# A change to a kernel

A Trainium2 kernel in Tile for eight cores. Each change is traced through the code before it is run; then its result is given, and at the end why.

## The inputs

From the reference program:

~~~python
D_MODEL = 1024
BATCH = 1
SEQ = 1024
DEPTH = 2
GRID_W = 64
D_MIX = 1024
EPS = 1e-6
POOL_WIDTH = 256
POOL_WINDOWS = (2, 4, 8, 16)
POOL_GROUPS = 4
POOL_GDIM = POOL_WIDTH // POOL_GROUPS
ATTN_HEADS = 8
ATTN_KV_HEADS = 2
HEAD_DIM = 64
ATTN_GROUP = ATTN_HEADS // ATTN_KV_HEADS
ATTN_WIDTH = ATTN_HEADS * HEAD_DIM
KV_WIDTH = ATTN_KV_HEADS * HEAD_DIM
Q_BLOCK = 128
ROPE_THETA = 10000.0
GDN_HEADS = 4
GDN_DK = 64
GDN_DV = 64
GDN_QK_WIDTH = GDN_HEADS * GDN_DK
GDN_WIDTH = GDN_HEADS * GDN_DV
GDN_CONV = 5
GDN_CHUNK = 64
N_DIR = 2
D_FF = 2816
FFN_CONV = 3
IN_SIZES = (POOL_WIDTH, ATTN_WIDTH, KV_WIDTH, KV_WIDTH, GDN_QK_WIDTH, GDN_QK_WIDTH, GDN_WIDTH, GDN_WIDTH, N_DIR * GDN_HEADS, N_DIR * GDN_HEADS)
D_IN = sum(IN_SIZES)
kernel_name = "hybrid_pool_gqa_gdn_encoder"
_drawn_inputs = setup_float32
def setup_float32(seed: int = 0) -> dict:
    key = jax.random.key(0)
    ks = jax.random.split(key, 20)
    f32 = jnp.float32
    nrm = lambda k, shape, scale: jax.random.normal(k, shape, f32) * scale
    x = jax.random.normal(ks[0], (BATCH, SEQ, D_MODEL), f32)
    pre_mix_norm = 1.0 + nrm(ks[1], (DEPTH, D_MODEL), 0.02)
    post_mix_norm = 1.0 + nrm(ks[2], (DEPTH, D_MODEL), 0.02)
    pre_ffn_norm = 1.0 + nrm(ks[3], (DEPTH, D_MODEL), 0.02)
    post_ffn_norm = 1.0 + nrm(ks[4], (DEPTH, D_MODEL), 0.02)
    w_in = nrm(ks[5], (DEPTH, D_MODEL, D_IN), D_MODEL ** -0.5)
    pool_w = nrm(ks[6], (DEPTH, POOL_GROUPS, POOL_GDIM, POOL_GDIM), POOL_GDIM ** -0.5)
    pool_scale = 1.0 + nrm(ks[7], (DEPTH, POOL_WIDTH), 0.1)
    q_norm = 1.0 + nrm(ks[8], (DEPTH, HEAD_DIM), 0.02)
    k_norm = 1.0 + nrm(ks[9], (DEPTH, HEAD_DIM), 0.02)
    gdn_conv = nrm(ks[10], (DEPTH, GDN_CONV, 2 * GDN_QK_WIDTH + GDN_WIDTH), GDN_CONV ** -0.5)
    gdn_a_log = jnp.log(jax.random.uniform(ks[11], (DEPTH, N_DIR, GDN_HEADS), f32, 1.0, 16.0))
    dt = jnp.exp(jax.random.uniform(ks[12], (DEPTH, N_DIR, GDN_HEADS), f32, jnp.log(0.001), jnp.log(0.1)))
    gdn_dt_bias = dt + jnp.log(-jnp.expm1(-dt))
    gdn_norm = 1.0 + nrm(ks[13], (DEPTH, GDN_DV), 0.02)
    w_out = nrm(ks[14], (DEPTH, D_MIX, D_MODEL), D_MIX ** -0.5)
    w_up = nrm(ks[15], (DEPTH, D_MODEL, 2 * D_FF), D_MODEL ** -0.5)
    ffn_conv = nrm(ks[16], (DEPTH, FFN_CONV, 2 * D_FF), FFN_CONV ** -0.5)
    w_down = nrm(ks[17], (DEPTH, D_FF, D_MODEL), D_FF ** -0.5)
    return {"x": x, "pre_mix_norm": pre_mix_norm, "post_mix_norm": post_mix_norm, "pre_ffn_norm": pre_ffn_norm, "post_ffn_norm": post_ffn_norm, "w_in": w_in, "pool_w": pool_w, "pool_scale": pool_scale, "q_norm": q_norm, "k_norm": k_norm, "gdn_conv": gdn_conv, "gdn_a_log": gdn_a_log, "gdn_dt_bias": gdn_dt_bias, "gdn_norm": gdn_norm, "w_out": w_out, "w_up": w_up, "ffn_conv": ffn_conv, "w_down": w_down}
def setup_float32(seed=0):
    import zlib
    import numpy as np
    out = dict(_drawn_inputs(seed))
    spreads = {}
    factors = {'post_ffn_norm': 3.478, 'q_norm': 8.0, 'k_norm': 8.0, 'gdn_norm': 4.722}
    for name, (base, spread) in spreads.items():
        noise = np.random.default_rng([zlib.crc32(name.encode()), seed]).standard_normal(out[name].shape)
        drawn = base * np.exp(spread * noise) if base else spread * noise
        out[name] = __import__('jax').numpy.asarray(drawn.astype(out[name].dtype))
    for name, factor in factors.items():
        out[name] = (out[name] * factor).astype(out[name].dtype)
    return out
def setup_inputs():
    return {k: jnp.asarray(v).astype(jnp.bfloat16) for k, v in setup_float32(0).items()}
~~~

## The kernel

This version passes the check below. Parts that the changes do not touch are left out, as marked.

~~~python
import numpy as np
import ml_dtypes
import concourse.bass as bass
from concourse import mybir
A = mybir.AluOpType
F = mybir.ActivationFunctionType
AX = mybir.AxisListType
BF = mybir.dt.bfloat16
F32 = mybir.dt.float32
I32 = mybir.dt.int32
GRP = [list(range(8))]
ALL = ("core_a", "core_b", "hbm")
NEG = -30000.0
def input_shard_spec():
    return {
        "x": (None, ALL, None),
        "w_down": (None, ALL, None),
        "pool_w": (None, ("core_a", "core_b"), None, "hbm"),
        "pool_scale": (None, ALL),
    }
def _bf(a):
    return np.ascontiguousarray(a, dtype=np.float32).astype(ml_dtypes.bfloat16)
def _consts():
    i = np.arange(128)
    eye = np.eye(128)
# ... lines 26 to 31 left out
    for lev in range(7):
# ... lines 33 to 35 left out
        m = ((i[:, None] // (2 * n)) == b[None, :]) & (((i[:, None] // n) % 2) == 0)
        lv.append(-m.astype(np.float32))
    i2 = np.stack([i < 64, i >= 64], 1).astype(np.float32)
    cst = np.concatenate([eye, anti, le, gt, neg_strict, neg_incl_t, np.ones((128, 128)), i2] + lv, 1)
    t = np.arange(1024)
    pos = np.stack([t // 64, t % 64], -1).astype(np.float32)
# ... lines 42 to 44 left out
    C = np.stack([c, c], 2).reshape(1024, 64)
# ... lines 46 to 48 left out
    for core in range(8):
        w = (2, 4, 8, 16)[core // 2]
        def full(tile):
            out = np.zeros((3, 128, 128), np.float32)
            for tt in range(128):
                g = tile * 128 + tt
                lo, hi = max(g - w // 2, 0), min(g - w // 2 + w, 1024)
                for src in range(lo, hi):
                    r = src - (tile - 1) * 128
                    out[r // 128, r % 128, tt] += 1.0 / (hi - lo)
                out[1, tt, tt] -= 1.0
            return out
# ... lines 61 to 67 left out
def kernel(tc, ins, outs):
    nc = tc.nc
    V, S, G, T = nc.vector, nc.scalar, nc.gpsimd, nc.tensor
# ... lines 71 to 77 left out
    rope_d = nc.inline_tensor(rope_np, name="rope_tab")
    bands_d = nc.inline_tensor(bands_np, name="bands_tab")
    from contextlib import ExitStack
    with ExitStack() as es:
        cp = es.enter_context(tc.sbuf_pool(name="cp", bufs=1))
        wp = es.enter_context(tc.sbuf_pool(name="wp", bufs=1))
        cur = []
        def push(name):
            st = ExitStack()
            cur.append((st, st.enter_context(tc.sbuf_pool(name=name, bufs=1))))
        def pop():
            cur.pop()[0].close()
        TAGS = {"S": 1, "B": 3, "T": 2, "G": 1, "U": 3, "E": 2}
        pcur = []
        def ppush(name):
            st = ExitStack()
            pcur.append((st, st.enter_context(tc.psum_pool(name=name, bufs=1))))
        def ppop():
            pcur.pop()[0].close()
        def ps2(tag, name, dt=F32):
            return pcur[-1][1].tile([128, 1024 if dt == F32 else 2048], dt, tag=tag, bufs=TAGS[tag], name=name)
        def ps1(tag, name, dt=F32):
            return pcur[-1][1].tile([128, 512 if dt == F32 else 1024], dt, tag=tag, bufs=TAGS[tag], name=name)
        def sb(name, shape, dt=BF, bufs=None, pool=-1):
            p = cur[pool][1]
            if bufs:
                return p.tile(shape, dt, name=name, bufs=bufs)
            return p.tile(shape, dt, name=name)
        def mm(o, l, r, start=True, stop=True):
            T.matmul(o, l, r, start=start, stop=stop)
        gate = []
        def ld(**kw):
            i = nc.sync.dma_start(**kw)
            if gate:
                tc.add_manual_dep(i.ins, gate[-1].ins.name, mybir.DependencyInfo(mybir.DependencyClass.Sync, mybir.DependencyReason.DATA), reason="load order")
            return i
        h = cp.tile([128, 1024], F32, name="h")
        x_in = cp.tile([128, 1024], BF, name="x_in")
        ld(out=x_in[:], in_=ins["x"][0, :, :])
        cst = cp.tile([128, cst_np.shape[1]], BF, name="cst")
        eye, anti, LE, GT, NST, NIT, ONE = [cst[:, k * 128:(k + 1) * 128] for k in range(7)]
        SEL = cst[:, 896:898]
        lvm = [cst[:, 898 + 64 * k:898 + 64 * (k + 1)] for k in range(7)]
        W, P, wbc = {}, {}, {}
        def bcast_row(name, ap_row, n, pool=None, tag=None):
            t = cp.tile([128, n], BF, name=name, tag=tag or name)
            ld(out=t[:], in_=ap_row.broadcast_to([128, n]))
            return t
        def load_norm(l, nm):
            wbc[nm, l] = bcast_row(f"{nm}{l}", ins[nm][l:l + 1, :], 1024, tag=nm)
        win_groups = ((1024, 1536), (1536, 2064), (256, 768), (768, 1024), (0, 256))
        def load_win(l, groups=win_groups):
            if ("in", l) not in W:
                W["in", l] = wp.tile([128, 8, 2064], BF, name="w_in")
            src = ins["w_in"][l].rearrange("(k p) f -> p k f", p=128)
            for a, b in groups:
                ld(out=W["in", l][:, :, a:b], in_=src[:, :, a:b])
        def load_wout(l):
            w = wp.tile([128, 8, 1024], BF, name="w_out")
            src = ins["w_out"][l].rearrange("(k p) f -> p k f", p=128)
            for k in range(0, 8, 2):
                ld(out=w[:, k:k + 2, :], in_=src[:, k:k + 2, :])
            W["out", l] = w
        def load_up(l):
            w = wp.tile([128, 8, 2, 352], BF, name="w_up")
            for gv in range(2):
                src = ins["w_up"][l, :, bass.ds(pid * 352 + gv * 2816, 352)].rearrange("(k p) f -> p k f", p=128)
                ld(out=w[:, :, gv, :], in_=src)
            W["up", l] = w
        def load_down(l):
            w = wp.tile([128, 3, 1024], BF, name="w_down")
            ld(out=w[:, 0:2, :], in_=ins["w_down"][l, 0:256, :].rearrange("(k p) f -> p k f", p=128))
            ld(out=w[0:96, 2, :], in_=ins["w_down"][l, 256:352, :])
            W["down", l] = w
# ... lines 152 to 156 left out
        def load_small_a(l):
            P["alog", l] = bcast_row(f"alog{l}", ins["gdn_a_log"][l:l + 1].rearrange("o d h -> o (d h)"), 8)
            P["dtb", l] = bcast_row(f"dtb{l}", ins["gdn_dt_bias"][l:l + 1].rearrange("o d h -> o (d h)"), 8)
            cw = cp.tile([128, 2, 5], BF, name=f"cw{l}")
            ld(out=cw[0:64, 0, :], in_=gc[l, :, bass.ds(h64, 64)].rearrange("k p -> p k"))
            ld(out=cw[64:128, 0, :], in_=gc[l, :, bass.ds(h64 + 256, 64)].rearrange("k p -> p k"))
            ld(out=cw[0:64, 1, :], in_=gc[l, :, bass.ds(h64 + 512, 64)].rearrange("k p -> p k"))
            ld(out=cw[64:128, 1, :], in_=gc[l, :, bass.ds(h64, 64)].rearrange("k p -> p k"))
            P["cw", l] = cw
        def load_small_b(l):
            for nm, n in (("q_norm", 64), ("k_norm", 64), ("gdn_norm", 64)):
                P[nm, l] = bcast_row(f"{nm}{l}", ins[nm][l:l + 1, :], n)
        def load_small_c(l):
            P["psc", l] = bcast_row(f"psc{l}", ins["pool_scale"][l:l + 1, :], 32)
            pw = cp.tile([64, 32], BF, name=f"pw{l}")
            ld(out=pw[:], in_=ins["pool_w"][l, 0, :, :])
            P["pw", l] = pw
        def load_small_d(l):
            fc = cp.tile([128, 3, 2, 3], BF, name=f"fc{l}")
            for gv in range(2):
                for j, n in ((0, 128), (1, 128), (2, 96)):
                    ld(out=fc[0:n, j, gv, :], in_=ins["ffn_conv"][l, :, bass.ds(pid * 352 + (gv * 2816 + j * 128), n)].rearrange("k p -> p k"))
            P["fcb", l] = fc
        load_small_a(0)
        load_win(0, win_groups[1:2])
        rope = cp.tile([128, 2, 64], F32, name="rope")
# ... lines 183 to 186 left out
        bands = cp.tile([128, 5, 128], BF, name="bands")
        ld(out=bands[:].rearrange("p a b -> p (a b)"), in_=bands_d[bass.ds(pid, 1), :, :].rearrange("o p f -> p (o f)"))
        def tables_a(l):
            na = cp.tile([128, 8], F32, name=f"na{l}")
            S.activation(na[:], P["alog", l][:], F.Exp)
            V.tensor_scalar(out=na[:], in0=na[:], scalar1=-1.0, scalar2=None, op0=A.mult)
            P["na", l] = na
        def tables_b(l):
            tb = cp.tile([128, 2, 10, 64], F32, name=f"rt{l}", tag="rt")
            for nm, h0, nh, sc in (("q_norm", 0, 8, 0.125), ("k_norm", 8, 2, 1.0)):
                nw = P[nm, l]
                V.scalar_tensor_tensor(out=tb[:, 0, h0], in0=rope[:, 0, :], scalar=sc, in1=nw[:], op0=A.mult, op1=A.mult)
                o4 = tb[:, 1, h0].rearrange("p (a t f) -> p a t f", a=2, t=2)
                r4 = rope[:, 1, :].rearrange("p (a t f) -> p a t f", a=2, t=2)
                n4 = nw[:].rearrange("p (a t f) -> p a t f", a=2, t=2)
                for t in range(2):
                    V.scalar_tensor_tensor(out=o4[:, :, t, :], in0=r4[:, :, t, :], scalar=sc, in1=n4[:, :, 1 - t, :], op0=A.mult, op1=A.mult)
                for i_ in range(2):
                    G.tensor_copy(tb[:, i_, h0 + 1:h0 + nh], tb[:, i_, h0:h0 + 1].broadcast_to([128, nh - 1, 64]))
            P["rt", l] = tb
        def tables_c(l):
            cwf = cp.tile([128, 2, 5], F32, name=f"cwf{l}")
# ... lines 209 to 211 left out
            dg = cp.tile([128, 2, 5, 128], BF, name=f"dg{l}", tag="dg")
            for j in range(2):
                for t in range(5):
                    V.tensor_scalar(out=dg[:, j, t, :], in0=eye, scalar1=cwf[:, j, t:t + 1], scalar2=None, op0=A.mult)
            P["dg", l] = dg
            gn = cp.tile([128, 64], F32, name=f"gn{l}")
            V.tensor_scalar(out=gn[:], in0=P["gdn_norm", l][:], scalar1=0.5, scalar2=None, op0=A.mult)
            P["gn", l] = gn
        def tables_d(l):
            f32c = cp.tile([128, 3, 2, 3], F32, name=f"fcf{l}")
            G.tensor_copy(f32c[:, 0:2], P["fcb", l][:, 0:2])
            G.tensor_copy(f32c[0:96, 2], P["fcb", l][0:96, 2])
            P["fc", l] = f32c
        QF = []
        for lev in range(7):
            q = cp.tile([128, 8, 128], BF, name=f"qf{lev}")
            QF.append(q)
        V.tensor_copy(h[:, 0:512], x_in[:, 0:512])
        S.activation(h[:, 512:1024], x_in[:, 512:1024], F.Copy)
        tables_a(0)
        order = es.enter_context(tc.manual_schedule(engines={mybir.EngineType.Pool}))
        def rsqrt(name, ss, n, scale, eps):
            x, i_, y, a_ = [sb(k + name, [128, n], d) for k, d in (("nx", F32), ("ni", I32), ("ny", F32), ("na_", F32))]
            V.tensor_scalar(out=x[:], in0=ss, scalar1=scale, scalar2=eps, op0=A.mult, op1=A.add)
            V.tensor_scalar(out=i_[:], in0=x[:].bitcast(I32), scalar1=1, scalar2=None, op0=A.logical_shift_right)
            V.tensor_scalar(out=y[:].bitcast(I32), in0=i_[:], scalar1=-1.0, scalar2=float(0x5F3759DF), op0=A.mult, op1=A.add)
# ... lines 238 to 246 left out
            return y
        def row_rstd(name, halves):
            ss = sb("ss_" + name, [128, 2], F32)
            for i_, src in enumerate(halves):
                junk = sb("junk", [128, 512], BF)
                S.activation(junk[:], src, F.Square, accum_out=ss[:, i_:i_ + 1])
            st = sb("st_" + name, [128, 1], F32)
            V.tensor_tensor(out=st[:], in0=ss[:, 0:1], in1=ss[:, 1:2], op=A.add)
            return rsqrt(name, st[:], 1, 1.0 / 1024, 1e-6)
        def transp(dst_ps, src, ident=None):
            n = src.shape[0]
            T.transpose(dst_ps, src, eye[0:n, 0:n] if ident is None else ident)
        def odd(ap, n):
            return ap.rearrange("p e (b t n) -> p (e b) t n", t=2, n=n)[:, :, 1, :]
        def even(ap, n):
            return ap.rearrange("p e (b t n) -> p (e b) t n", t=2, n=n)[:, :, 0, :]
        HV = (slice(0, 512), slice(512, 1024))
        for l in range(2):
            win = W["in", l]
            ppush("pmx")
            push("mix")
            push("p2")
            push("p1")
            hi, lo, hw = sb("xhi", [128, 1024]), sb("xlo", [128, 1024]), sb("hw", [128, 1024], F32)
            xT, xTl = sb("xT", [128, 8, 128]), sb("xTl", [128, 8, 128])
            wn = wbc["pre_mix_norm", l]
            sb2 = lambda *a, **k: sb(*a, pool=1, **k)
            U_, T_ = [sb2(f"U{g}", [128, 4, 128]) for g in range(2)], [sb2(f"T{g}", [128, 4, 128]) for g in range(2)]
            for i_, c in enumerate(HV):
                V.tensor_tensor(out=hi[:, c], in0=h[:, c], in1=wn[:, c], op=A.mult)
                G.tensor_tensor(out=hw[:, c], in0=h[:, c], in1=wn[:, c], op=A.mult)
                G.tensor_tensor(out=lo[:, c], in0=hw[:, c], in1=hi[:, c], op=A.subtract)
            for g in range(2):
                G.tensor_copy(U_[g][:], eye[:, None, :].broadcast_to([128, 4, 128]))
                G.tensor_copy(T_[g][:], eye[:, None, :].broadcast_to([128, 4, 128]))
            rs = row_rstd("a", [h[:, c] for c in HV])
            for src, dst, tg in ((hi, xT, "B"), (lo, xTl, "G")):
                for hf in range(2):
                    p = ps1(tg, "ptx", BF)
                    for k in range(4):
                        transp(p[:, k * 128:(k + 1) * 128], src[:, (hf * 4 + k) * 128:(hf * 4 + k + 1) * 128])
                    o = dst[:, hf * 4:hf * 4 + 4].rearrange("p a b -> p (a b)")
                    if tg == "B" and hf == 0:
                        V.tensor_copy(o, p[:, 0:512])
                    else:
                        S.activation(o, p[:, 0:512], F.Copy)
            def proj(o, a, b, both=False):
                n = 16 if both else 8
                for k in range(n):
                    mm(o, (xT if k < 8 else xTl)[:, k % 8, :], win[:, k % 8, a:b], start=k == 0, stop=k == n - 1)
            p3 = ps1("T", "pg3")
            proj(p3[:, 0:16], 2048, 2064)
            p1 = ps1("B", "pg1")
            proj(p1[:, 0:512], 1024, 1536)
            p2 = ps1("B", "pg2")
            proj(p2[:, 0:256], 1536, 1792)
            g3 = sb("g3", [128, 4, 3, 64])
            V.tensor_scalar(out=g3[:, :, 1:3, :].rearrange("p h t d -> p t h d"), in0=p1[:].rearrange("p (t h d) -> p t h d", t=2, h=4), scalar1=rs[:, 0:1], scalar2=None, op0=A.mult)
            S.activation(g3[:, :, 0, :], p2[:, 0:256].rearrange("p (h d) -> p h d", h=4), F.Copy, scale=rs[:, 0:1])
            ba = sb("ba", [128, 16], F32)
            V.tensor_scalar(out=ba[:], in0=p3[:, 0:16], scalar1=rs[:, 0:1], scalar2=None, op0=A.mult)
            gq_s, gv_s = sb("gq_s", [128, 8, 128]), sb("gv_s", [128, 8, 128])
            pt, pv = ps1("B", "ptg", BF), ps1("G", "ptv", BF)
            for s_ in range(8):
                idn = anti if s_ % 2 else eye
                transp(pt[:, s_ * 128:(s_ + 1) * 128], g3[:, s_ // 2, 1:3, :].rearrange("p t d -> p (t d)"), idn)
            for s_ in range(8):
                idn = anti if s_ % 2 else eye
                transp(pv[:, s_ * 128:(s_ + 1) * 128], g3[:, s_ // 2, 0:2, :].rearrange("p t d -> p (t d)"), idn)
            V.tensor_copy(gq_s[:].rearrange("p a b -> p (a b)"), pt[:])
            S.activation(gv_s[:].rearrange("p a b -> p (a b)"), pv[:], F.Copy)
            gb = sb("gb", [128, 8, 2], F32)
            t8 = [sb(f"t8{i_}", [128, 8], F32) for i_ in range(6)]
            S.activation(t8[0][:], ba[:, 0:8], F.Tanh, scale=0.5)
            V.tensor_scalar(out=gb[:, :, 1], in0=t8[0][:], scalar1=0.5, scalar2=0.5, op0=A.mult, op1=A.add)
            V.tensor_tensor(out=t8[1][:], in0=ba[:, 8:16], in1=P["dtb", l][:], op=A.add)
            S.activation(t8[2][:], t8[1][:], F.Abs)
            S.activation(t8[2][:], t8[2][:], F.Exp, scale=-1.0)
            V.tensor_scalar(out=t8[3][:], in0=t8[2][:], scalar1=-0.25, scalar2=0.94, op0=A.mult, op1=A.add)
            V.tensor_tensor(out=t8[3][:], in0=t8[3][:], in1=t8[2][:], op=A.mult)
            for _ in range(2):
                S.activation(t8[4][:], t8[3][:], F.Exp)
                V.scalar_tensor_tensor(out=t8[5][:], in0=t8[2][:], scalar=1.0, in1=t8[4][:], op0=A.add, op1=A.subtract)
                V.scalar_tensor_tensor(out=t8[4][:], in0=t8[2][:], scalar=1.0, in1=t8[4][:], op0=A.add, op1=A.add)
                V.reciprocal(t8[4][:], t8[4][:])
                V.scalar_tensor_tensor(out=t8[5][:], in0=t8[5][:], scalar=2.0, in1=t8[4][:], op0=A.mult, op1=A.mult)
                V.tensor_tensor(out=t8[3][:], in0=t8[3][:], in1=t8[5][:], op=A.add)
            V.scalar_tensor_tensor(out=t8[5][:], in0=t8[1][:], scalar=0.0, in1=t8[3][:], op0=A.max, op1=A.add)
            V.tensor_tensor(out=gb[:, :, 0], in0=t8[5][:], in1=P["na", l][:], op=A.mult)
            gbh = sb("gbh", [128, 16])
            V.tensor_copy(gbh[:], gb[:].rearrange("p a b -> p (a b)"))
            p4 = ps1("T", "pgr")
            mm(p4[:, 0:16], anti, gbh[:])
# ... lines 340 to 343 left out
            with tc.collective(replica_groups=GRP, shared_outs=[gq_r[:], gv_r[:], gb_r[:]], sems=3) as cc:
                sent = [(o, i_, cc.remote_dma_broadcast_einops(o, src, remote_sem=cc.sems[i_], rearrange="R p S f -> S p R f"))
                        for i_, (o, src) in enumerate(((gq_r[:], gq_s[:]), (gv_r[:], gv_s[:]), (gb_r[:], gbs[:].rearrange("p h d k -> p (h d) k"))))]
                for o, i_, n in sent:
                    cc.wait_inc(cc.sems[i_], n, acquire=[o])
            if l == 0:
                tables_c(0)
                for q in QF:
                    V.memset(q[:], 0.0)
            gA, gB, gbo = sb2("gA", [128, 8, 128]), sb2("gB", [128, 8, 128]), sb2("gbo", [128, 8, 2])
            for s_ in range(8):
                G.tensor_copy(gB[:, s_, :], gv_r[:, bass.ds(slot_of[s_], 1), :].rearrange("p o f -> p (o f)"))
            if l == 0:
                tables_b(0)
            pP = ps2("S", "pP")
            pqk_, pvv = pP[:, 0:640], pP[:, 640:768]
            proj(pP[:, 512:640], 768, 896, both=True)
            proj(pvv, 896, 1024)
            proj(pP[:, 0:512], 256, 768, both=True)
            v_s = sb("v_s", [128, 2, 4, 64])
            S.activation(v_s[:], pvv.rearrange("p (j o f) -> p j o f", j=2, o=1).broadcast_to([128, 2, 4, 64]), F.Copy, scale=rs[:, 0:1])
            r2_ = sb("r2_", [128, 1], F32)
            V.scalar_tensor_tensor(out=r2_[:], in0=rs[:], scalar=1.0 / 64, in1=rs[:], op0=A.mult, op1=A.mult)
            qkh, klo = sb("qkh", [128, 10, 128]), sb("klo", [128, 2, 64])
            tb = P["rt", l]
            t1, t2 = hw[:, 0:640], sb("t2", [128, 640], F32)
            S.activation(t2[:], pqk_, F.Square)
            ss = sb("ssn", [128, 10], F32)
            V.tensor_reduce(out=ss[:], in_=t2[:].rearrange("p (h d) -> p h d", d=64), op=A.add, axis=AX.X)
            V.tensor_tensor(out=t1, in0=pqk_, in1=tb[:, 0].rearrange("p h d -> p (h d)"), op=A.mult)
            s4 = pqk_.rearrange("p (m t f) -> p m t f", t=2, f=16)
            b4 = tb[:, 1].rearrange("p h (a t f) -> p (h a) t f", t=2, f=16)
            d4 = t2[:].rearrange("p (m t f) -> p m t f", t=2, f=16)
# ... lines 377 to 380 left out
            t13 = t1.rearrange("p (h d) -> p h d", d=64)
            V.scalar_tensor_tensor(out=t13, in0=t13, scalar=rs[:, 0:1], in1=rr[:, :, None].broadcast_to([128, 10, 64]), op0=A.mult, op1=A.mult)
            S.activation(qkh[:, :, 0:64], t13, F.Copy)
            V.tensor_tensor(out=qkh[:, 0:8, 64:128], in0=t13[:, 0:8], in1=qkh[:, 0:8, 0:64], op=A.subtract)
            V.tensor_tensor(out=klo[:], in0=t13[:, 8:10], in1=qkh[:, 8:10, 0:64], op=A.subtract)
            S.activation(qkh[:, 8:10, 64:128], t13[:, 8:10], F.Copy)
            ptq, ptk = ps1("T", "ptq", BF), ps1("T", "ptk", BF)
            for j in range(8):
                transp(ptq[:, j * 128:(j + 1) * 128], qkh[:, j, :])
            for j in range(2):
                transp(ptk[:, j * 128:(j + 1) * 128], qkh[:, 8 + j, :])
                transp(ptk[0:64, 256 + j * 128:256 + (j + 1) * 128], klo[:, j, :])
            qt_s, kh_s, kl_s = sb("gq_s", [128, 8, 128]), sb("gv_s", [128, 8, 128]), sb("kl_s", [64, 2, 4, 128])
            V.tensor_copy(qt_s[:].rearrange("p a b -> p (a b)"), ptq[:])
            S.activation(kh_s[:].rearrange("p (j o) f -> p j o f", j=2), ptk[:, 0:256].rearrange("p (j o f) -> p j o f", j=2, o=1).broadcast_to([128, 2, 4, 128]), F.Copy)
            V.tensor_copy(kl_s[:], ptk[0:64, 256:512].rearrange("p (j o f) -> p j o f", j=2, o=1).broadcast_to([64, 2, 4, 128]))
            qt, kh, kl, vv, uu = sb("qt", [128, 8, 128], pool=0), sb("kh", [128, 8, 128], pool=0), sb("kl", [64, 8, 128], pool=0), sb("vv", [128, 8, 64], pool=0), sb("uu", [128, 8, 64], pool=0)
# ... lines 398 to 403 left out
            sA, sB = sb2("sA", [128, 8, 128]), sb2("sB", [128, 8, 128])
            for s_ in range(8):
                V.tensor_copy(gA[:, s_, :], gq_r[:, bass.ds(slot_of[s_], 1), :].rearrange("p o f -> p (o f)"))
            for s_ in range(8):
                V.tensor_copy(gbo[:, s_, :], gb_r[:, bass.ds(slot_of[s_], 1), :].rearrange("p o f -> p (o f)"))
            def conv(j, src, dst):
                sf, df = src[:].rearrange("p a b -> p (a b)"), dst[:].rearrange("p a b -> p (a b)")
                for half in range(2):
                    pc = ps1("B", "pc")
                    b0, b1 = half * 512, half * 512 + 512
                    for i_, t in enumerate((2, 0, 1, 3, 4)):
                        a, b = max(b0, 2 - t), min(b1, 1024 - (t - 2))
                        mm(pc[:, a - b0:b - b0], P["dg", l][:, j, t, :], sf[:, a + t - 2:b + t - 2], start=i_ == 0, stop=i_ == 4)
                    th = sb2("th", [128, 512], F32, bufs=2)
                    S.activation(th[:], pc[:], F.Tanh)
                    V.scalar_tensor_tensor(out=df[:, b0:b1], in0=th[:], scalar=1.0, in1=pc[:], op0=A.add, op1=A.mult)
# ... lines 420 to 454 left out
            for lev in range(7):
# ... lines 456 to 458 left out
                for g in range(2):
# ... lines 460 to 468 left out
                    if lev < 6:
                        m2 = T.matmul(v3(pu_[:, 256:512]), eye, even(T_[g][:], n), start=False, stop=False, skip_group_check=True)
                        tc.add_manual_dep(m2.ins, m1.ins.name, mybir.DependencyInfo(mybir.DependencyClass.NoSync, mybir.DependencyReason.DATA), reason="bank start")
# ... lines 472 to 491 left out
            for e in e_all:
                transp(ptt[:, e * 128:(e + 1) * 128], sB[:, e, :])
            S.activation(tv[:], ptt[:].rearrange("p (e f) -> p e f", e=8)[:, :, 0:64], F.Copy)
            G.tensor_tensor(out=RB[:, :, 0:64], in0=tv[:], in1=sc[:, 0, :, None].broadcast_to([128, 8, 64]), op=A.mult)
            G.tensor_tensor(out=glI[:], in0=eye[0:64, None, 0:64].broadcast_to([64, 8, 64]), in1=eG[0:64, 2, :, None].broadcast_to([64, 8, 64]), op=A.mult)
            for hf in range(2):
                es_ = slice(hf * 4, hf * 4 + 4)
                gmf = Gm[:, es_, :].rearrange("p a b -> p (a b)")
                pd = ps1("G", "pdt")
                mm(pd[:], GT, gmf, True, False)
                mm(pd[:].rearrange("p (a b) -> p a b", a=4), eye, NIT[:, None, :].broadcast_to([128, 4, 128]), False, True)
                S.activation(DT[:, es_].rearrange("p a b -> p (a b)"), pd[:], F.Exp)
                pe = ps1("G", "per")
                mm(pe[0:64, :], ONE[:, 0:64], gmf)
                S.activation(eR[:, es_].rearrange("p a b -> p (a b)"), pe[0:64, :], F.Exp)
            for hf in range(2):
                pqk = ps1("G", "pqk")
                for e in range(4):
                    mm(pqk[:, e * 128:(e + 1) * 128], sA[64:128, hf * 4 + e, :], sB[64:128, hf * 4 + e, :])
                V.tensor_tensor(out=QD[:, hf * 4:hf * 4 + 4].rearrange("p a b -> p (a b)"), in0=pqk[:], in1=DT[:, hf * 4:hf * 4 + 4].rearrange("p a b -> p (a b)"), op=A.mult)
            G.tensor_tensor(out=qg[:], in0=sA[0:64], in1=eR[:], op=A.mult)
            p5 = ps1("G", "pu")
            proj(p5[:, 0:256], 0, 256)
            u_s = sb("u_s", [128, 4, 2, 64])
            S.activation(u_s[:], p5[:, 0:256].rearrange("p (j o f) -> p j o f", j=4, o=1).broadcast_to([128, 4, 2, 64]), F.Copy, scale=rs[:, 0:1])
            with tc.collective(replica_groups=GRP, shared_outs=[uu[:]], sems=1) as cc:
                n2 = cc.remote_dma_broadcast_einops(uu[:], u_s[:].rearrange("p j o f -> p (j o) f"), remote_sem=cc.sems[0], rearrange="R p S f -> S p R f")
                cc.wait_inc(cc.sems[0], n2, acquire=[uu[:]])
            p6 = ps1("G", "pz")
            proj(p6[:, 0:256], 1792, 2048)
            zraw, zth = sb("zraw", [128, 256], F32, pool=0), sb("zth", [128, 256], F32)
            S.activation(zraw[:], p6[:, 0:256], F.Copy, scale=rs[:, 0:1])
            S.activation(zth[:], zraw[:], F.Tanh, scale=0.5)
            V.scalar_tensor_tensor(out=zraw[:], in0=zth[:], scalar=1.0, in1=zraw[:], op0=A.add, op1=A.mult)
            zs = sb("zs", [128, 4, 64], F32, pool=0)
            G.tensor_tensor(out=zs[:], in0=zraw[:].rearrange("p (h d) -> p h d", h=4), in1=P["gn", l][:, None, :].broadcast_to([128, 4, 64]), op=A.mult)
            UW = sb2("UW", [128, 8, 128])
            MTs, W2, Sall = sb2("MTs", [64, 8, 64]), sb2("W2", [64, 8, 128]), sb2("Sall", [64, 8, 64])
            for g in range(2):
                es_ = slice(g * 4, g * 4 + 4)
                puw = ps1("B", "puw")
                for e in range(4):
                    mm(puw[:, e * 128:(e + 1) * 128], U_[g][:, e, :], RB[:, g * 4 + e, :])
                uo = UW[:, es_].rearrange("p e f -> p (e f)")
                if g == 0:
                    V.tensor_copy(uo, puw[:])
                else:
                    S.activation(uo, puw[:], F.Copy)
            pm = ps1("B", "pm")
            mm(pm[0:64, :], eye[0:64, 0:64], glI[:].rearrange("p a b -> p (a b)"), True, False)
            for e in e_all:
                mm(pm[0:64, e * 64:(e + 1) * 64], UW[:, e, 64:128], kg[:, e, :], False, e == 7)
            V.tensor_copy(MTs[:].rearrange("p a b -> p (a b)"), pm[0:64, :])
            for s_ in range(7):
                psc_ = ps1("B", "pscan")
                mm(psc_[0:64, 0:64], kg[:, s_, :], UW[:, s_, 0:64], True, s_ == 0)
                if s_:
                    mm(psc_[0:64, 0:64], MTs[:, s_, :], Sall[:, s_, :], False, True)
                V.tensor_copy(Sall[:, s_ + 1, :], psc_[0:64, 0:64])
            for hf in range(2):
                es_ = slice(hf * 4, hf * 4 + 4)
                pw_ = ps1("B", "pw_")
                mm(pw_[0:64, :], eye[0:64, 0:64], qg[:, es_].rearrange("p a b -> p (a b)"), True, False)
                for e in range(4):
                    mm(pw_[0:64, e * 128:(e + 1) * 128], UW[:, hf * 4 + e, 64:128], QD[:, hf * 4 + e, :], False, e == 3)
                S.activation(W2[:, es_].rearrange("p a b -> p (a b)"), pw_[0:64, :], F.Copy)
            OGs = sb2("OGs", [128, 8, 64])
            for s_ in range(8):
                po = ps1("B", "po")
                mm(po[:, 0:64], QD[:, s_, :], UW[:, s_, 0:64], True, s_ == 0)
                if s_:
                    mm(po[:, 0:64], W2[:, s_, :], Sall[:, s_, :], False, True)
                V.tensor_scalar(out=OGs[:, bass.ds(slot_of[s_], 1), :].rearrange("p o f -> p (o f)"), in0=po[:, 0:64], scalar1=sc[:, 3, s_:s_ + 1], scalar2=None, op0=A.mult)
            Yas = sb2("Yas", [128, 8, 64])
            khf = kh[:].rearrange("p a b -> p (a b)")
            klf = kl[:].rearrange("p a b -> p (a b)")
            for t in range(8):
                pS = ps2("S", "pS")
                for c in HV:
                    mm(pS[:, c], qt[:, t, :], khf[:, c], True, False)
                    mm(pS[:, c], qt[0:64, t, :], klf[:, c], False, True)
                mx = sb2("mx", [128, 1], F32, bufs=2)
                rm = V.tensor_reduce(out=mx[:], in_=pS[:], op=A.max, axis=AX.X, negate=True)
                if t == 1:
                    gate.append(rm)
                    if l == 0:
                        load_wout(0)
# ... lines 579 to 584 left out
                    if l == 0:
                        for fn in (load_small_a, load_small_b, load_small_c):
                            fn(1)
                    gate.pop()
                Pm = sb2("Pm", [128, 1024], BF, bufs=2)
                den = sb2("den", [128, 1], F32, bufs=2)
                S.activation(Pm[:], pS[:], F.Exp, bias=mx[:], accum_out=den[:])
                pT = ps1("T", "pT", BF)
                for k in range(8):
                    transp(pT[:, k * 128:(k + 1) * 128], Pm[:, k * 128:(k + 1) * 128])
                PT = sb2("PT", [128, 8, 128], BF, bufs=2)
                S.activation(PT[:].rearrange("p a b -> p (a b)"), pT[:], F.Copy)
                pO = ps1("T", "pO")
                for k in range(8):
                    mm(pO[:, 0:64], PT[:, k, :], vv[:, k, :], k == 0, k == 7)
                V.reciprocal(den[:], den[:])
                V.tensor_scalar(out=Yas[:, t, :], in0=pO[:, 0:64], scalar1=den[:, 0:1], scalar2=None, op0=A.mult)
            Yps = sb2("Yps", [128, 8, 32])
            pl_sb = sb2("pl_sb", [64, 8, 128])
            pmx = ps1("T", "pmx")
            for hf in range(2):
                ppl = ps1("G", "ppl")
                for t in range(hf * 4, hf * 4 + 4):
                    o = ppl[0:64, (t % 4) * 128:(t % 4 + 1) * 128]
                    parts = [(t, 1 if t == 0 else 3 if t == 7 else 2)]
                    if t > 0:
                        parts.append((t - 1, 0))
                    if t < 7:
                        parts.append((t + 1, 4))
                    for i_, (tt, bd) in enumerate(parts):
                        mm(o, uu[:, tt, :], bands[:, bd, :], i_ == 0, i_ == len(parts) - 1)
                S.activation(pl_sb[:, hf * 4:hf * 4 + 4].rearrange("p a b -> p (a b)"), ppl[0:64, :], F.Copy)
            for t in range(8):
                mm(pmx[:, t * 32:(t + 1) * 32], pl_sb[:, t, :], P["pw", l][:])
            V.tensor_tensor(out=Yps[:], in0=pmx[:, 0:256].rearrange("p (t c) -> p t c", c=32), in1=P["psc", l][:, None, :].broadcast_to([128, 8, 32]), op=A.mult)
            pop()
            push("p3")
            Yp, Ya, Og = sb("Yp", [128, 8, 32]), sb("Ya", [128, 8, 64]), sb("Og", [128, 8, 64])
            with tc.collective(replica_groups=GRP, shared_outs=[Yp[:], Ya[:], Og[:]], sems=3) as cc:
                sent = [(o, i_, cc.remote_dma_broadcast_einops(o, src, remote_sem=cc.sems[i_], rearrange="R p S f -> S p R f"))
                        for i_, (o, src) in enumerate(((Yp[:], Yps[:]), (Og[:], OGs[:]), (Ya[:], Yas[:])))]
                for o, i_, n in sent:
                    cc.wait_inc(cc.sems[i_], n, acquire=[o])
# ... lines 628 to 634 left out
            pog3 = pog[:, 0:256].rearrange("p (h d) -> p h d", d=64)
            mm(pog3, eye, og4[:, :, 0, :], True, False)
            mm(pog3, anti, og4[:, :, 1, :], False, True)
            sqo = sb("sqo", [128, 4, 64], F32)
            S.activation(sqo[:].rearrange("p a b -> p (a b)"), pog[:, 0:256], F.Square)
# ... lines 640 to 648 left out
            for ks in ((0, 1), (6, 7), (2, 3, 4, 5)):
                py = ps1("B", "py", BF)
                for i_, k in enumerate(ks):
                    transp(py[:, i_ * 128:(i_ + 1) * 128], ysrc[k])
                V.tensor_copy(yT[:, ks[0]:ks[-1] + 1].rearrange("p a b -> p (a b)"), py[:, 0:128 * len(ks)])
            pmix = ps2("S", "pmix")
            for c in HV:
                for i_, k in enumerate((0, 1, 6, 7, 2, 3, 4, 5)):
                    mm(pmix[:, c], yT[:, k, :], W["out", l][:, k, c], i_ == 0, i_ == 7)
            def post_norm(name, ps, w):
                r = row_rstd(name, [ps[:, c] for c in HV])
                t = sb("pn", [128, 1024], F32)
                for c in HV:
                    V.scalar_tensor_tensor(out=t[:, c], in0=ps[:, c], scalar=r[:, 0:1], in1=w[:, c], op0=A.mult, op1=A.mult)
                    V.tensor_tensor(out=h[:, c], in0=h[:, c], in1=t[:, c], op=A.add)
# ... lines 664 to 666 left out
            pop()
            push("ffn")
            r = row_rstd("pf", [h[:, c] for c in HV])
            xf, xfT = sb("xf", [128, 1024]), sb("xfT", [128, 2, 512])
            for i_, c in enumerate(HV):
                V.scalar_tensor_tensor(out=xf[:, c], in0=h[:, c], scalar=r[:, 0:1], in1=wbc["pre_ffn_norm", l][:, c], op0=A.mult, op1=A.mult)
                pxf = ps1("B", "pxf", BF)
                for k in range(4):
                    transp(pxf[:, k * 128:(k + 1) * 128], xf[:, (i_ * 4 + k) * 128:(i_ * 4 + k + 1) * 128])
                S.activation(xfT[:, i_, :], pxf[:, 0:512], F.Copy)
            ppop()
            ppush("pff")
            XF = [sb(f"XF{i_}", [128, 8, 512]) for i_ in range(2)]
            with tc.collective(replica_groups=GRP, shared_outs=[x_[:] for x_ in XF], sems=2) as cc:
                ns = [cc.remote_dma_broadcast_einops(XF[i_][:], xfT[:, i_, :], remote_sem=cc.sems[i_], repeat="R p f -> S p R f") for i_ in range(2)]
                for i_ in range(2):
                    cc.wait_inc(cc.sems[i_], ns[i_], acquire=[XF[i_][:]])
            XF4 = [x_[:].rearrange("p s (k t) -> p s k t", k=4) for x_ in XF]
            act = sb("act", [128, 3, 1024])
            fcw = P["fc", l]
            for j, m in ((0, 128), (1, 128), (2, 96)):
                cs = []
                for gv_ in range(2):
                    pu = ps2("U", "pup")
                    for kh_ in range(2):
                        for hf in range(2):
                            for k in range(4):
                                mm(pu[0:m, hf * 512:(hf + 1) * 512].rearrange("p (s t) -> p s t", s=4), W["up", l][:, kh_ * 4 + k, gv_, j * 128:j * 128 + m],
                                   XF4[kh_][:, hf * 4:hf * 4 + 4, k, :], kh_ == 0 and k == 0, kh_ == 1 and k == 3)
                    c1 = sb(f"c1{gv_}", [128, 1024], F32)
                    ev_ = S.activation(c1[0:m], pu[0:m, :], F.Copy, scale=fcw[0:m, j, gv_, 1:2])
                    if l == 0 and j == 0 and gv_ == 0:
                        gate.append(ev_)
                        load_norm(1, "pre_mix_norm")
                        load_win(1)
# ... lines 702 to 706 left out
                    V.scalar_tensor_tensor(out=c1[0:m, 0:1023], in0=pu[0:m, 1:1024], scalar=fcw[0:m, j, gv_, 2:3], in1=c1[0:m, 0:1023], op0=A.mult, op1=A.add)
                    cs.append(c1)
                ga = sb("ga", [128, 1024])
                S.activation(ga[0:m], cs[0][0:m], F.Gelu_apprx_tanh)
# ... lines 711 to 715 left out
            FP, FR = [sb(f"FP{c}", [128, 8, 256]) for c in range(4)], [sb(f"FR{c}", [128, 8, 256]) for c in range(4)]
            i_ = 0
            for c in range(4):
                for t in range(0, 8, 2):
# ... lines 720 to 724 left out
                    if i_ % 2:
                        S.activation(o, pdn[:], F.Copy)
                    else:
                        V.tensor_copy(o, pdn[:])
# ... lines 729 to 754 left out
~~~

## The check

Each version is built for the chip and then run in the instruction-level simulator with its race detector on. The run must end, and the outputs must be finite and agree with the reference within bounds. A version can fail by a data race, a semaphore race, a deadlock, NaN or inf, wrong values, a read of memory that it has not written, or a refusal by the build. The simulator fills memory that was never written with NaN and refuses most reads of bytes that still belong to an earlier tile. Tile gives a tile its slot at its first write; tiles of one tag take their slots in the order in which the code first writes them, while other ready work may be reordered; a deadlock over slots is found when the kernel is built.

## Change 1, to the kernel above

~~~diff
--- before.py
+++ after.py
@@ -87,7 +87,7 @@
             cur.append((st, st.enter_context(tc.sbuf_pool(name=name, bufs=1))))
         def pop():
             cur.pop()[0].close()
-        TAGS = {"S": 1, "B": 3, "T": 2, "G": 1, "U": 3, "E": 2}
+        TAGS = {"S": 1, "B": 3, "T": 1, "G": 1, "U": 3, "E": 1}
         pcur = []
         def ppush(name):
             st = ExitStack()
@@ -98,6 +98,10 @@
             return pcur[-1][1].tile([128, 1024 if dt == F32 else 2048], dt, tag=tag, bufs=TAGS[tag], name=name)
         def ps1(tag, name, dt=F32):
             return pcur[-1][1].tile([128, 512 if dt == F32 else 1024], dt, tag=tag, bufs=TAGS[tag], name=name)
+        warm = []
+        def keep_warm(src, n):
+            for _ in range(n):
+                T.matmul(warm[-1][:, 0:256], eye, src, start=False, stop=True, skip_group_check=True)
         def sb(name, shape, dt=BF, bufs=None, pool=-1):
             p = cur[pool][1]
             if bufs:
@@ -264,6 +268,7 @@
         for l in range(2):
             win = W["in", l]
             ppush("pmx")
+            warm.append(pcur[-1][1].tile([128, 384], F32, tag="W", bufs=1, name="pW"))
             push("mix")
             push("p2")
             push("p1")
@@ -279,42 +284,48 @@
             for g in range(2):
                 G.tensor_copy(U_[g][:], eye[:, None, :].broadcast_to([128, 4, 128]))
                 G.tensor_copy(T_[g][:], eye[:, None, :].broadcast_to([128, 4, 128]))
-            rs = row_rstd("a", [h[:, c] for c in HV])
-            for src, dst, tg in ((hi, xT, "B"), (lo, xTl, "G")):
+            def tposes(src, dst, tg, engines):
                 for hf in range(2):
                     p = ps1(tg, "ptx", BF)
                     for k in range(4):
                         transp(p[:, k * 128:(k + 1) * 128], src[:, (hf * 4 + k) * 128:(hf * 4 + k + 1) * 128])
                     o = dst[:, hf * 4:hf * 4 + 4].rearrange("p a b -> p (a b)")
-                    if tg == "B" and hf == 0:
+                    if engines[hf] is V:
                         V.tensor_copy(o, p[:, 0:512])
                     else:
                         S.activation(o, p[:, 0:512], F.Copy)
+            tposes(hi, xT, "B", (V, V))
+            rs = row_rstd("a", [h[:, c] for c in HV])
             def proj(o, a, b, both=False):
                 n = 16 if both else 8
                 for k in range(n):
                     mm(o, (xT if k < 8 else xTl)[:, k % 8, :], win[:, k % 8, a:b], start=k == 0, stop=k == n - 1)
-            p3 = ps1("T", "pg3")
-            proj(p3[:, 0:16], 2048, 2064)
             p1 = ps1("B", "pg1")
             proj(p1[:, 0:512], 1024, 1536)
             p2 = ps1("B", "pg2")
             proj(p2[:, 0:256], 1536, 1792)
+            p3 = ps1("T", "pg3")
+            proj(p3[:, 0:16], 2048, 2064)
             g3 = sb("g3", [128, 4, 3, 64])
             V.tensor_scalar(out=g3[:, :, 1:3, :].rearrange("p h t d -> p t h d"), in0=p1[:].rearrange("p (t h d) -> p t h d", t=2, h=4), scalar1=rs[:, 0:1], scalar2=None, op0=A.mult)
-            S.activation(g3[:, :, 0, :], p2[:, 0:256].rearrange("p (h d) -> p h d", h=4), F.Copy, scale=rs[:, 0:1])
             ba = sb("ba", [128, 16], F32)
             V.tensor_scalar(out=ba[:], in0=p3[:, 0:16], scalar1=rs[:, 0:1], scalar2=None, op0=A.mult)
+            S.activation(g3[:, :, 0, :], p2[:, 0:256].rearrange("p (h d) -> p h d", h=4), F.Copy, scale=rs[:, 0:1])
             gq_s, gv_s = sb("gq_s", [128, 8, 128]), sb("gv_s", [128, 8, 128])
-            pt, pv = ps1("B", "ptg", BF), ps1("G", "ptv", BF)
+            pt, pv = ps1("B", "ptg", BF), ps1("T", "ptv", BF)
             for s_ in range(8):
                 idn = anti if s_ % 2 else eye
                 transp(pt[:, s_ * 128:(s_ + 1) * 128], g3[:, s_ // 2, 1:3, :].rearrange("p t d -> p (t d)"), idn)
+            tposes(lo, xTl, "G", (S, S))
+            V.tensor_copy(gq_s[:].rearrange("p a b -> p (a b)"), pt[:])
             for s_ in range(8):
                 idn = anti if s_ % 2 else eye
                 transp(pv[:, s_ * 128:(s_ + 1) * 128], g3[:, s_ // 2, 0:2, :].rearrange("p t d -> p (t d)"), idn)
-            V.tensor_copy(gq_s[:].rearrange("p a b -> p (a b)"), pt[:])
-            S.activation(gv_s[:].rearrange("p a b -> p (a b)"), pv[:], F.Copy)
+            pP = ps2("S", "pP")
+            proj(pP[:, 512:640], 768, 896, both=True)
+            pvv = pP[:, 640:768]
+            proj(pvv, 896, 1024)
+            proj(pP[:, 0:512], 256, 768, both=True)
             gb = sb("gb", [128, 8, 2], F32)
             t8 = [sb(f"t8{i_}", [128, 8], F32) for i_ in range(6)]
             S.activation(t8[0][:], ba[:, 0:8], F.Tanh, scale=0.5)
@@ -322,9 +333,10 @@
             V.tensor_tensor(out=t8[1][:], in0=ba[:, 8:16], in1=P["dtb", l][:], op=A.add)
             S.activation(t8[2][:], t8[1][:], F.Abs)
             S.activation(t8[2][:], t8[2][:], F.Exp, scale=-1.0)
+            S.activation(gv_s[:].rearrange("p a b -> p (a b)"), pv[:], F.Copy)
             V.tensor_scalar(out=t8[3][:], in0=t8[2][:], scalar1=-0.25, scalar2=0.94, op0=A.mult, op1=A.add)
             V.tensor_tensor(out=t8[3][:], in0=t8[3][:], in1=t8[2][:], op=A.mult)
-            for _ in range(2):
+            for _ in range(1):
                 S.activation(t8[4][:], t8[3][:], F.Exp)
                 V.scalar_tensor_tensor(out=t8[5][:], in0=t8[2][:], scalar=1.0, in1=t8[4][:], op0=A.add, op1=A.subtract)
                 V.scalar_tensor_tensor(out=t8[4][:], in0=t8[2][:], scalar=1.0, in1=t8[4][:], op0=A.add, op1=A.add)
@@ -355,11 +367,7 @@
                 G.tensor_copy(gB[:, s_, :], gv_r[:, bass.ds(slot_of[s_], 1), :].rearrange("p o f -> p (o f)"))
             if l == 0:
                 tables_b(0)
-            pP = ps2("S", "pP")
-            pqk_, pvv = pP[:, 0:640], pP[:, 640:768]
-            proj(pP[:, 512:640], 768, 896, both=True)
-            proj(pvv, 896, 1024)
-            proj(pP[:, 0:512], 256, 768, both=True)
+            pqk_ = pP[:, 0:640]
             v_s = sb("v_s", [128, 2, 4, 64])
             S.activation(v_s[:], pvv.rearrange("p (j o f) -> p j o f", j=2, o=1).broadcast_to([128, 2, 4, 64]), F.Copy, scale=rs[:, 0:1])
             r2_ = sb("r2_", [128, 1], F32)
@@ -542,12 +550,14 @@
             for e in e_all:
                 mm(pm[0:64, e * 64:(e + 1) * 64], UW[:, e, 64:128], kg[:, e, :], False, e == 7)
             V.tensor_copy(MTs[:].rearrange("p a b -> p (a b)"), pm[0:64, :])
+            pscan = ps1("G", "pscan")
             for s_ in range(7):
-                psc_ = ps1("B", "pscan")
-                mm(psc_[0:64, 0:64], kg[:, s_, :], UW[:, s_, 0:64], True, s_ == 0)
+                T.matmul(pscan[0:64, s_ * 64:(s_ + 1) * 64], kg[:, s_, :], UW[:, s_, 0:64], start=s_ == 0, stop=s_ == 0, skip_group_check=True)
+            for s_ in range(7):
+                o = pscan[0:64, s_ * 64:(s_ + 1) * 64]
                 if s_:
-                    mm(psc_[0:64, 0:64], MTs[:, s_, :], Sall[:, s_, :], False, True)
-                V.tensor_copy(Sall[:, s_ + 1, :], psc_[0:64, 0:64])
+                    T.matmul(o, MTs[:, s_, :], Sall[:, s_, :], start=False, stop=True, skip_group_check=True)
+                V.tensor_copy(Sall[:, s_ + 1, :], o)
             for hf in range(2):
                 es_ = slice(hf * 4, hf * 4 + 4)
                 pw_ = ps1("B", "pw_")
@@ -594,7 +604,7 @@
                     transp(pT[:, k * 128:(k + 1) * 128], Pm[:, k * 128:(k + 1) * 128])
                 PT = sb2("PT", [128, 8, 128], BF, bufs=2)
                 S.activation(PT[:].rearrange("p a b -> p (a b)"), pT[:], F.Copy)
-                pO = ps1("T", "pO")
+                pO = pcur[-1][1].tile([128, 64], F32, tag="O", bufs=1, name="pO")
                 for k in range(8):
                     mm(pO[:, 0:64], PT[:, k, :], vv[:, k, :], k == 0, k == 7)
                 V.reciprocal(den[:], den[:])
@@ -676,6 +686,7 @@
                 S.activation(xfT[:, i_, :], pxf[:, 0:512], F.Copy)
             ppop()
             ppush("pff")
+            warm.append(pcur[-1][1].tile([128, 512], F32, tag="W", bufs=1, name="pW"))
             XF = [sb(f"XF{i_}", [128, 8, 512]) for i_ in range(2)]
             with tc.collective(replica_groups=GRP, shared_outs=[x_[:] for x_ in XF], sems=2) as cc:
                 ns = [cc.remote_dma_broadcast_einops(XF[i_][:], xfT[:, i_, :], remote_sem=cc.sems[i_], repeat="R p f -> S p R f") for i_ in range(2)]
~~~

### Trace

1. The hunks, in order.
- `TAGS`: T goes from 2 to 1 and E from 2 to 1.
- New `warm` list and `keep_warm` helper, a matmul into `warm[-1]`.
- In `pmx`, a tile `pW` [128, 384] F32, tag W, bufs 1.
- `tposes`: the hi transposes come before `row_rstd`, with both evacuations on V. The lo transposes move after `ptg`, evacuated on S.
- `pg3` is projected after `pg1` and `pg2`; `ptv` moves from tag G to T; the three `pP` projections move ahead of the gate arithmetic.
- The `gv_s` copy moves down the S queue, and the softplus refinement loop runs once instead of twice.
- The old `pP` block is removed; `pqk_` remains.
- The scan uses one G tile `pscan`, seven 64-column slices, with raw flags.
- `pO` gets its own tag O, [128, 64] F32.
- In `pff`, a tile `pW` [128, 512], tag W.

2. PSUM space in `pmx`. Before: S 1 × 4096 B = 2 banks, B 3, T 2, G 1, which is 8. After: S 2, B 3, T 1, G 1, which is 7, plus W at 1536 B and O at 256 B. Unpadded, W and O add up to 1792 B, under one 2048 B bank, for 16128 B of 16384 B. With each tag rounded up to a bank they need 9 banks, or 18432 B, which is over. Does W take a bank? No printed line calls `keep_warm`, so nothing writes or reads `pW`. A tile gets its slot at its first write, so `pW` never asks for one. Live demand is then S 2 + B 3 + T 1 + G 1 + O 1 = 8. A pool that reserves every named tag, rounded to banks, would still refuse the kernel. This remains the main doubt.

3. PSUM space in `pff`. U is 3 × 2 = 6 banks, E is 1 and W is 1, giving 8. Before, it was 6 + 2 = 8. It fits even if W is counted.

4. Would the unwritten `pW` be read? The only access is inside `keep_warm`, which is not called. No NaN comes from it.

5. The hi transposes. `engines[hf] is V` compares the same captured object, so (V, V) selects `V.tensor_copy` twice and (S, S) selects activation. Both copies move BF PSUM to BF SBUF, 512 columns, which is legal. `xT` is complete before `proj(p1...)` reads it. `rs` is computed after the transposes but before `g3`, its first reader.

6. The lo transposes and `pP`. `proj(..., both=True)` reads `xTl` for k = 8..15; `tposes(lo, xTl, "G", (S, S))` stands above it. Tag G has one slot: half 0 is copied by S, then half 1 takes the slot. Neither S copy waits for half 1's transposes in a cycle. `lo` comes from Pool instructions issued earlier, and none of those needs PE. `win` columns 256:1024 come from loads requested before the loop, or for layer 1 during the previous FFN; the earlier reader simply waits for them. Some of those load lines are left out.

7. Tag T with one slot: is there a cycle? First trips are `pg3`, `ptv`, `pgr`. `ba` reads `pg3`, freeing it for `ptv`. `ptv` is read by the `gv_s` copy, which sits on S after the Tanh, Abs and Exp on `ba`; those need only `pg3` results. `pgr` needs `gbh`, which follows on V. No arrow points back.

8. The pair `ptq, ptk = ps1("T"...), ps1("T"...)` now shares one slot. PE writes 8 transposes into `ptq`; `ptk`'s first transpose waits for `V.tensor_copy(qt_s..., ptq[:])`. Does that copy wait for `ptk`? It reads only `ptq` and writes `qt_s`, whose slot is the old `gq_s`, freed when the first collective has sent it. In V order it precedes the `kl_s` copy, which does read `ptk`. There is no cycle, only a stall.

9. Attention, t = 0, 1, 7. `pT` takes T, S copies it to `PT`, and the next `pT` follows. `pO` takes O and is released by the `Yas` product before the next t writes it. The two no longer compete. After t = 7, `pmx` takes T. `pO` has 64 columns and every use is `pO[:, 0:64]`, so it is in bounds. Left-out lines may use T or E as well, and are not guessed at.

10. `pP` now holds S across the first collective. It is freed by the `v_s`, Square, t1 and rope readers. Those need `tables_b(0)` and `rs`, never `pS`. The next printed S tile is `pS`, later. `pvv` columns 640:768 and the slice 512:640 lie in bank 2 of the tile, while 0:512 lies in bank 1. Each group finishes before the next begins in the same bank, so a later start clears bits of finished data only. The Trainium skill (PSUM) says the clear leaves data alone.

11. One softplus pass. With u in (0, 1], the start u(0.94 − 0.25u) gives 0.690 against 0.6931 at u = 1, 0.4075 against 0.4055 at 0.5, and 0.0915 against 0.0953 at 0.1. The step 2(1+u−e^y)/(1+u+e^y) has a cubic remainder of about e³/12. With e about 0.004 that is near 5e-9; for small u the error is at most 0.06u and its cube is negligible. `gbh` is then BF, far coarser. Values hold.

12. The scan. s_ = 0 has start=True and writes columns 0:64; it clears the bank's bits on partitions 0–63. s_ = 1..6 have start=False onto clear bits, so they overwrite, as the Trainium skill (PSUM) says. Second loop, s_ = 1: `MTs` times `Sall[:, 1]` adds onto 64:128, whose bits are set. s_ = 6 ends at column 448, under 512. `Sall[:, 7]` is written at s_ = 6. `Sall[:, 0]` is never read, because `if s_` guards it.

13. Can s_ = 1 run ahead of s_ = 0? The slices are disjoint, and no manual dependency like "bank start" is drawn. s_ = 0 reads `UW[:, 0]` and `kg[:, 0]`; s_ = 1..3 read the same `UW` half, from g = 0, and s_ = 4..6 read the later half. s_ = 0 is ready no later than any of them on the printed lines, is first in code, and makes the tile's first write. TensorE completes matmuls in program order, as the Trainium skill (TensorE) states. Order is plausible.

14. V against PE on the `pscan` bank. The copy for s_ = 0 comes after all seven first-loop matmuls in code; the matmul for s_ = 1 reads `Sall[:, 1]`, which that copy writes. Tile serialises two engines in one bank of one tensor. No collision follows.

15. Forecast. The riskiest space item is W beside O; no printed call writes `pW`, so live demand is 8 banks. The riskiest new access is the start=False slices of `pscan`, closed by the start=True matmul at s_ = 0 being first in code and first ready. A pass is somewhat likelier than not. The leading alternative is a build refusal for a ninth PSUM bank.

Verdict before the run: it passes the check (chance of passing: 54 in 100).

### Result

The version was refused by the build.

~~~text
ValueError: Not enough space for pool "pmx" with 18 kb per partition, max_allocated=0 in MemoryType.PSUM. There was 8 banks left
Pool allocated at kernel.py:114
~~~

## Trying a fix

Step 2 did the decisive sum: with each tag of `pmx` rounded to a bank, S 2, B 3, T 1, G 1, W 1 and O 1 make 9 banks, the message's 18 kb against 8 banks left. Its discount for the unwritten `pW` is wrong, because space is reserved per tag; W and O must share one bank.

~~~diff
--- before.py
+++ after.py
@@ -269,5 +269,5 @@
             win = W["in", l]
             ppush("pmx")
-            warm.append(pcur[-1][1].tile([128, 384], F32, tag="W", bufs=1, name="pW"))
+            warm.append(pcur[-1][1].tile([128, 448], F32, tag="W", bufs=1, name="pW"))
             push("mix")
             push("p2")
@@ -605,5 +605,5 @@
                 PT = sb2("PT", [128, 8, 128], BF, bufs=2)
                 S.activation(PT[:].rearrange("p a b -> p (a b)"), pT[:], F.Copy)
-                pO = pcur[-1][1].tile([128, 64], F32, tag="O", bufs=1, name="pO")
+                pO = warm[-1][:, 384:448]
                 for k in range(8):
                     mm(pO[:, 0:64], PT[:, k, :], vv[:, k, :], k == 0, k == 7)
~~~

Tag O disappears, so `pmx` holds S 2, B 3, T 1, G 1 and W 1, exactly 8 banks; `pff` stays at 8. `pO` occupies columns 384:448 of `pW`, clear of `keep_warm`'s 0:256, and each t waits for the previous `Yas` read of the same bytes. The bank's clear by `start=True` meets no open group. A remaining risk is left-out users of the single T or E slot. Chance of passing: 77 in 100.

The patched version passed the check.

The run confirms that `pmx` fits with `pO` inside `pW`; the patched version was not run on a chip. The patch cures the fault for the check. "W and O must share one bank" is too strong: the earlier `pO = ps1("T", "pO")` also makes 8 banks. Given up is `pO`'s own tag: a `keep_warm` call would write the bank from which the `Yas` product reads. No printed line makes one.

## Why change 1 failed

The deciding rule is that a PSUM pool's size follows its tags, each slot padded to a whole number of banks, and not the tiles that are live. It comes from Tile's allocation, which pads every PSUM tile to a bank, and the refusal shows that a tag nothing writes is counted too. Before the change the tags S, B, T and G took 2 + 3 + 2 + 1 = 8 banks, with no further tag in the pool.

On a chip. The build refuses this version, so no program exists and nothing reaches a chip.

The trace in hindsight. Step 2 is where it went wrong. It reached the right total, "9 banks, or 18432 B, which is over", then set it aside with "A tile gets its slot at its first write, so `pW` never asks for one." The slot rule says when a tile receives its place inside a pool. It was assumed, without checking, to decide the pool's size as well. The `tile()` call for `pW` runs on every pass of the layer loop, whether or not anything writes the tile.

Step 15 carried the same error into the forecast, though it named a ninth bank as the leading alternative. Step 9's remark that `pT` and `pO` no longer compete still holds in the patched version, where `pO` is a slice of `pW` and not a tile of tag T.

Step 3 counted W in `pff`, and its 8 banks hold.

To carry over. When a change adds a tag to a PSUM pool whose tiles are placed without `offset=`, sum bufs × whole banks over every tag that a `tile()` call names, including tiles that nothing writes, and compare the sum with the banks left for the pool, which are 8 in this kernel, where no other PSUM pool is open.
